# A change to a kernel

A Trainium2 kernel in raw Bass. Each change is traced through the code before it is run; then its result is given, and at the end why.

## The inputs

From the reference program:

~~~python
D_MODEL = 1024
BATCH = 1
SEQ = 256
DEPTH = 2
HEAD_DIM = 64
ROT_DIM = HEAD_DIM // 4
ROPE_THETA = 500000.0
DIL_GROUPS = ((128, 1), (512, 4), (2048, 16))
HEADS_PER_DIL_GROUP = 2
N_HEADS_A = len(DIL_GROUPS) * HEADS_PER_DIL_GROUP
N_HEADS_B = 6
N_HEADS_M = 4
MOBA_BLOCK = 256
MOBA_TOPK = 3
MOBA_Q_CHUNK = 32
N_MEM = 256
D_FF = 4 * D_MODEL
N_BRANCH = 3
WIDTH_A = N_HEADS_A * HEAD_DIM
WIDTH_A_OUT = HEADS_PER_DIL_GROUP * HEAD_DIM
WIDTH_B = N_HEADS_B * HEAD_DIM
WIDTH_M = N_HEADS_M * HEAD_DIM
D_IN = 3 * WIDTH_A + 3 * WIDTH_B + WIDTH_M + N_BRANCH * D_MODEL
RMS_EPS = 1e-6
NEG_INF = -1e30
DEPTH_2 = 1
GRID_W = 64
CTX_LEN = 256
MLA_HEADS = 8
QK_NOPE = 128
QK_ROPE = 64
V_DIM = 128
Q_LORA = 384
KV_LORA = 256
ROPE_BASE = 10000.0
ROPE_PAIRS = QK_ROPE // 4
Q_BLOCK = 128
ATTN_SCALE = (QK_NOPE + QK_ROPE) ** -0.5
MLA_WIDTH = MLA_HEADS * V_DIM
ML_HEADS = 4
ML_INNER = 1024
ML_HEAD_DIM = ML_INNER // ML_HEADS
QKV_BLOCK = 4
QKV_NBLK = ML_INNER // QKV_BLOCK
def setup_inputs(seed=0):
    out = dict(first_inputs(seed))
    for name, value in second_inputs(seed + 1).items():
        if name != "x":
            out[name + "_2"] = value
    return out
def setup_inputs(seed=0):
    import zlib
    import numpy as np
    out = dict(_drawn_inputs(seed))
    spreads = {}
    factors = {'norm_mix': 2.823,
     'norm_mem': 8.0,
     'ctx_2': 3.395,
     'b_mod_2': 3.679,
     'norm1_2': 8.0,
     'q_norm_2': 8.0,
     'w_uq_2': 3.277,
     'kv_norm_2': 8.0,
     'conv_b_2': 8.0,
     'w_gate_2': 2.681,
     'ml_norm_2': 47.966,
     'ml_skip_2': 8.0,
     'norm2_2': 8.0,
     'final_norm_2': 7.953}
    for name, (base, spread) in spreads.items():
        noise = np.random.default_rng([zlib.crc32(name.encode()), seed]).standard_normal(out[name].shape)
        drawn = base * np.exp(spread * noise) if base else spread * noise
        out[name] = jnp.asarray(drawn.astype(out[name].dtype))
    for name, factor in factors.items():
        out[name] = (out[name] * factor).astype(out[name].dtype)
    return out
~~~

## The kernel

This version passes the check below. Parts that the changes do not touch are left out, as marked.

~~~python
from contextlib import ExitStack
import numpy as np
import concourse.bass as bass
from concourse import mybir
ALU = mybir.AluOpType
ACT = mybir.ActivationFunctionType
F32 = mybir.dt.float32
F32R = mybir.dt.float32r
U32 = mybir.dt.uint32
AX_X = mybir.AxisListType.X
P = 128
D = 1024
T = 256
TT = T // P
KC = D // P
EPS = 1e-6
NEG = -1e30
DEPTH = 2
# ... lines 19 to 29 left out
MH, MD = 4, 256
# ... lines 31 to 36 left out
R = 8
UC, UN = 4, 512
UNITS1 = 64
R1 = 4
# ... lines 41 to 47 stand in the diff
MOD_STEPS = (51, 56, 60)
MOD_SUMS = 16 * len(WEIGHED)
LO_POOL = [(l, u) for l in range(DEPTH) for u in SPLIT if (l, u) not in LO_VECTOR]
def constants():
    p = np.arange(P)[:, None]
    c = np.arange(P)[None, :]
# ... lines 54 to 91 left out
    return at, np.ascontiguousarray(np.concatenate([np.asarray(a, np.float32) for a in parts.values()], 1))
# ... lines 93 to 95 left out
        first = jobs[-1]["first"] + len(jobs[-1]["heads"]) if jobs else 0
# ... lines 97 to 112 left out
NJ = len(JOBS)
NH = sum(len(job["heads"]) for job in JOBS)
GATE_PARTS = 8 * 6
def gate_parts(j, place):
    at = lambda slot: (2 * GATE_PARTS * slot + 2 * NJ + 1) // (2 * (2 * NJ + 1))
    slot = 2 * j + place if j < NJ else 2 * NJ
    if j == NJ and place == 0:
        return range(0)
    return range(at(slot), at(slot + 1))
def z_column(chunk):
    return P * chunk if chunk < 6 else (3 * WA + P * (chunk - 6) if chunk < 12 else COL_QM + P * (chunk - 12))
ROWS2 = []
for _name, _n in (("c_2", 8), ("c_ctx_2", 8), ("norm1_2", 8), ("q_norm_2", 3), ("kv_norm_2", 2),
# ... lines 126 to 133 stand in the diff
_XM, _Z, _GA, _GM = QL + KVL + PE2, QL + KVL + PE2 + D, QL + KVL + PE2 + 2 * D, QL + KVL + PE2 + 3 * D
IN_TILES = [(QL, KVL + PE2), (_XM, UN), (0, QL), (_Z, UN), (_XM + UN, UN), (_Z + UN, UN),
            (_GM, UN), (_GM + UN, UN), (_GA, UN), (_GA + UN, UN)]
U_IN = DEPTH * UNITS1
U_UQ = U_IN + 2 * len(IN_TILES)
U_UKV, U_OUT, U_EX = U_UQ + 4, U_UQ + 8, U_UQ + 12
U8 = U_EX
# ... lines 141 to 162 left out
        first = place[load[0]]
# ... lines 164 to 171 left out
def build(nc, w, out):
    at, _ = constants()
    start = {}
    with ExitStack() as ctx:
# ... lines 176 to 183 left out
        ring = sb("ring", [P, R, UC, UN])
        x = sb("x", [P, TT, D])
        xn = sb("xn", [P, TT, D])
        hT = sb("hT", [P, KC, T])
        consts = sb("consts", [P, sum(n for _, n in at.values())])
        rows1 = arena[0:48, 0:128]
        rows2 = arena[0:N_ROWS2, 128:256]
        cols = sb("cols", [P, 48 + N_ROWS2])
        g_feat = cols[:, 0:48].rearrange("p (i l c) -> p i l c", i=3, l=DEPTH)
# ... lines 193 to 203 left out
        def carve(first, *dims):
            n = int(np.prod(dims))
            v = arena[:, first:first + n]
            if len(dims) == 2:
                v = v.rearrange("p (a b) -> p a b", a=dims[0])
            if len(dims) == 3:
                v = v.rearrange("p (a b c) -> p a b c", a=dims[0], b=dims[1])
            return v
        ident = const("ident")
        z = carve(0, TT, D_IN)
# ... lines 214 to 219 stand in the diff
        PT = carve(18688, 2, 6, P)
        rope_a = carve(18688, TT, 384)
        rope_b = carve(19456, TT, 384)
        mod_acc = carve(25856, 3, UN)
        mod_slot = [carve(16384, UC, UN), xn[:, :, :].rearrange("p t (c n) -> p (t c) n", n=UN), carve(18432, UC, UN),
# ... lines 225 to 227 left out
        hT_hi = in_place("hT_hi", "hT", 0, [KC, T])
        hT_lo = in_place("hT_lo", "arena", 23808, [KC, T])
# ... lines 230 to 237 left out
        psum = ctx.enter_context(nc.psum_tensor("psum", [P, 8, UN], F32))
        DB = [psum[:, 2 * i:2 * i + 2, :] for i in range(4)]
        flat = [d.rearrange("p a b -> p (a b)") for d in DB]
        const_in = sem("const_in")
        late_in = sem("late_in")
        rest_in = sem("rest_in")
        cols_full = sem("cols_full")
        cols_sb = sem("cols_sb")
        x_in = sem("x_in")
        mem_in = sem("mem_in")
        sq_a = sem("sq_a")
# ... lines 249 to 254 stand in the diff
        slots_free = sem("slots_free")
        norm_a = sem("norm_a")
        norm_v = sem("norm_v")
        turn_full = sem("turn_full")
        turn_v = sem("turn_v")
        turn_a = sem("turn_a")
        turn_lo = sem("turn_lo")
# ... lines 262 to 352 left out
        junk = [xn_flat[:, 1024:1024 + MD], xn_flat[:, 0:MD]]
# ... lines 354 to 473 left out
        hid_a = sem("hid_a")
        hid_v = sem("hid_v")
# ... lines 476 to 482 stand in the diff
        HIGH_A = (3, 6, 9, 12, 13, 16, 17, 18)
        def scores(j):
            job = JOBS[j]
            wide = P * len(job["heads"][0][1])
            if len(job["heads"]) == 2:
                return DB[j % 2][:, :, 0:wide]
# ... lines 489 to 494 left out
        sums = rms[:, 0:4].rearrange("p (t n) -> p t n", t=TT)
# ... lines 496 to 506 left out
        def slot(u):
            s = ring_slot(u)
            return ring[:, s, :, :] if s < R else more_slots[s - R]
# ... lines 510 to 514 left out
        def landed(u):
            return slot_in[ring_slot(u)] if ring_slot(u) < R else more_in[ring_slot(u) - R]
        def slot_hi(u):
            return ring_hi[:, u % R1, :, :]
        def slot_lo(u):
            return ring_lo[:, u % R1, :, :]
        def unit_done(u):
            return R1 + u + 1
        def split_hi(act, l, u):
            act.wait_ge(slot_in[u % R1], l * (UNITS1 // R1) * 16 + 16 * (u // R1 + 1))
            act.wait_ge(slots_free, l * UNITS1 + unit_done(u - R1))
            c = SHORT.get(u, UC)
            act.activation(slot_hi(u)[:, 0:c, :], slot(u)[:, 0:c, :], ACT.Copy).then_inc(hi_sb, 1)
        def split2_hi(act, i):
            u, (c, n) = U_IN + i, SPLIT2[i]
            act.wait_ge(slot_in[u % R1], 16 * (u // R1 + 1))
            act.wait_ge(slots_free, unit_done(u - R1))
# ... lines 532 to 542 stand in the diff
        block = ctx.enter_context(nc.Block())
        def chunks(a):
            return a.rearrange("(c p) n -> p c n", p=P)
# ... lines 546 to 563 left out
        def sync_block2(sp, load):
# ... lines 565 to 582 left out
            def first_free(s):
# ... lines 584 to 600 left out
                elif s in (R + 8, R + 9):
                    sp.wait_ge(turn_full, FULL + 6)
                elif s == R + 10:
                    sp.wait_ge(slots_free, unit_done(U_OUT + 1))
# ... lines 605 to 608 left out
                elif s < R:
                    sp.wait_ge(slots_free, unit_done(U_OUT + s % R1))
# ... lines 611 to 627 left out
            for half in range(2):
                for load, held in EX_LATE[:2]:
                    if half:
                        sp.wait_ge(slots_free, unit_done(U_EX + held))
                    for i in load:
                        u, cs = U_EX + i, slice(half * D, half * D + D)
# ... lines 634 to 1150 left out
        def vector_block2(dve, x_features):
# ... lines 1152 to 1182 left out
            for i in range(6):
                v = q_lat[:, i, :] if i < 2 else kv_lat[:, i - 2, 0:KVL]
                n = v.shape[1]
                dve.tensor_tensor_reduce(out=xn_flat[:, 0:n], in0=v, in1=v, scale=1.0 / n, scalar=EPS, op0=ALU.mult, op1=ALU.add,
                                         accum_out=lat[:, 1, i:i + 1]).then_inc(lat_sq, 1)
# ... lines 1188 to 1340 left out
            def scale_gates(h0, t):
                cs = slice(MD * h0, MD * h0 + 2 * MD)
                dve.wait_ge(rows_in, 48)
                dve.tensor_tensor(zg[:, t, cs], zg[:, t, cs], ml_row[:, cs], ALU.mult).then_inc(zg_sb, 1)
# ... lines 1345 to 1377 left out
            def mask_rows(h):
# ... lines 1379 to 1382 left out
                for d in range(2):
                    g = psum[:, 2 + h % 2, d * T:(d + 1) * T].rearrange("p (t n) -> p t n", t=TT)
# ... lines 1385 to 1391 stand in the diff
                if h == MH - 2:
                    scale_gates(0, 0)
                    scale_gates(2, 0)
                if h == MH - 1:
                    head_means(slice(0, 4), 4)
# ... lines 1397 to 1403 left out
            def head_means(heads, ready):
                dve.wait_ge(hn_a, ready)
                dve.tensor_scalar(hst[:, 1, heads], hst[:, 0, heads], 1.0 / MD, EPS, ALU.mult, ALU.add).then_inc(mix_v, 1)
            def head_gates(h0, ready, mv):
                heads = slice(TT * h0, TT * h0 + 4)
                dve.wait_ge(hn_a, ready)
# ... lines 1410 to 1417 left out
            def head_sums(h0, mv):
                cs = slice(MD * h0, MD * h0 + 2 * MD)
                for t in range(TT):
                    dve.wait_ge(mix_v, mv)
                    dve.tensor_tensor(gated[:, t, cs], gated[:, t, cs], h_tok[:, t, cs], ALU.add).then_inc(mix_v, 1)
            def low_gated(half, src):
                k = slice(4 * half, 4 * half + 4)
                dve.tensor_tensor(gatedT_lo[half][:, :, :], src.rearrange("p (k t) -> p k t", k=4), hT_hi[:, k, :].bitcast(F32), ALU.subtract).then_inc(turn_lo, 1)
# ... lines 1426 to 1429 left out
            for h in range(MH):
# ... lines 1431 to 1437 left out
                if h == MH - 1:
                    scale_gates(2, 1)
                    dve.wait_ge(turn_a, TURN_A + 9)
# ... lines 1441 to 1474 left out
            for i, (t, half) in enumerate(((0, 0), (0, 1), (1, 0), (1, 1))):
                cs = slice(half * UN, (half + 1) * UN)
# ... lines 1477 to 1598 left out
        def scalar_block2(act):
            def high_parts(first, last):
                for i in range(first, last + 1):
                    split2_hi(act, i)
# ... lines 1603 to 1618 left out
            def x_squares(half):
                act.wait_ge(dn_x, 2 * (DEPTH - 1) + half + 1)
                act.wait_ge(h2_low, half + 1)
                for t in range(TT):
                    act.activation(psum[:, 4 + 2 * half + t, :], x[:, t, half * UN:(half + 1) * UN], ACT.Square,
                                   accum_out=part2[:, 0, t, half:half + 1]).then_inc(norm_a, 1)
# ... lines 1625 to 1701 left out
            for j in range(NJ2 + 1):
                if j in MAPS and MAPS[j][0]:
                    round_map(j)
                if j < NJ2:
# ... lines 1706 to 1708 left out
                    act.activation(prob[:, j % 2, :], psum[:, j % 2, :], ACT.Exp, scale=SCALE2, bias=nmx2[:, j:j + 1],
                                   accum_out=den2[:, j:j + 1]).then_inc(e2_sb, 1)
# ... lines 1711 to 1789 left out
            def square_half(t, half):
                act.activation(xn[:, t, half * UN:(half + 1) * UN], x[:, t, half * UN:(half + 1) * UN], ACT.Square,
                               accum_out=sums2[:, t, half:half + 1]).then_inc(norm_a, 1)
# ... lines 1793 to 1808 left out
            for t in range(TT):
                act.activation(aff[:, t, :], aff[:, t, :], ACT.Exp, bias=rst[:, 0, t:t + 1],
                               accum_out=rst[:, 1, t:t + 1]).then_inc(rt_a, 1)
            act.wait_ge(norm_v, NORM_V + 3)
            for t in range(TT):
                act.activation(xn[:, t, :].rearrange("p (k f) -> p k f", k=KC), x[:, t, :].rearrange("p (f k) -> p k f", k=KC), ACT.Copy,
                               scale=r_sq[:, t:t + 1]).then_inc(norm_a, 1)
# ... lines 1816 to 1856 left out
            act.activation(xn[:, 1, 0:UN], xn[:, 1, 0:UN], ACT.Copy, scale=stat[:, 1, 3:4]).then_inc(norm_a, 1)
        def squares_of(act, h):
            act.wait_ge(h_v, 8 * h + 8)
            for t in range(TT):
# ... lines 1861 to 1863 left out
                act.activation(junk[h // 2], h_tok[:, t, h * MD:(h + 1) * MD], ACT.Square, accum_out=hst[:, 0, i:i + 1]).then_inc(hn_a, 1)
# ... lines 1865 to 1877 left out
        def gpsimd_block2(pool):
# ... lines 1879 to 1891 left out
            for i in range(3):
# ... lines 1893 to 1896 left out
                for half in range(2):
                    cs = slice(4 * half, 4 * half + 4)
# ... lines 1899 to 1907 left out
            for half in range(2):
                cs = slice(4 * half, 4 * half + 4)
# ... lines 1910 to 1917 left out
            pool.wait_ge(sl_full, 3)
            pool.dma_start(last_row, w["final_norm_2"].partition_broadcast(P)).then_inc(rows_in, 16)
# ... lines 1920 to 1942 stand in the diff
                            sp.dma_start(rows2[a:a + n, :], rows_of(w[name])).then_inc(late_in, 16)
                    if l + 1 == DEPTH and u == 53:
# ... lines 1945 to 1951 left out
                    if u in MOD_LOADS:
# ... lines 1953 to 1955 left out
                        elif q == 2:
                            sp.wait_ge(mod_sb, 16 * WEIGHED.index((l, 1)) + 4 * slots[-1] + 4)
                        for j in slots:
                            c0 = UN * (4 * q + j)
                            sp.dma_start(mod_slot[j], w["w_mod_2"][0].rearrange("(h c p) n -> h p c n", h=DEPTH, p=P)[l, :, :, c0:c0 + UN])\
                              .then_inc(mod_in if j < 2 else rest_in, 16)
            sync_block2(sp, load)
        @block.tensor
        def _(pe):
# ... lines 1965 to 1978 stand in the diff
                    pe.wait_ge(slot_in[u % R1], l * (UNITS1 // R1) * 16 + 16 * (u // R1 + 1))
            def product(dst, lhsT, k0, u, nk=UC, n=UN, start=True, stop=True, first=0):
                for k in range(nk):
                    last = pe.matmul(dst, lhsT(k0 + k), slot(u)[:, first + k, 0:n],
                                     start=start and k == 0, stop=stop and k == nk - 1)
                return last
            def split_product(dst, hi, lo, k0, u, nk=UC, start=True, stop=True, first=0, n=UN):
                for k in range(nk):
                    w_hi, w_lo = slot_hi(u)[:, first + k, 0:n], slot_lo(u)[:, first + k, 0:n]
                    pe.matmul(dst, lo(k0 + k), w_hi, start=start and k == 0, stop=False)
                    pe.matmul(dst, hi(k0 + k), w_lo, start=False, stop=False)
                    last = pe.matmul(dst, hi(k0 + k), w_hi, start=False, stop=stop and k == nk - 1)
                return last
# ... lines 1992 to 2005 left out
            def keep_busy(bank, count):
                for _ in range(count):
                    pe.matmul(psum[:, bank, 0:P], ident, ident, start=True, stop=True)
            def tokens(a, t):
                return lambda k: a[:, k, t * P:(t + 1) * P]
# ... lines 2011 to 2016 left out
            def half_to_features(src, half, part=lambda v, k: v[:, k * P:(k + 1) * P]):
                for k in range(4):
                    for t in range(TT):
                        last = pe.transpose(flat[2 + half][:, k * T + t * P:k * T + (t + 1) * P],
                                            part(src[:, t, :], 4 * half + k), ident)
                last.then_inc(turn_full, 1)
            def to_features(src, part=lambda v, k: v[:, k * P:(k + 1) * P]):
                for half in range(2):
                    half_to_features(src, half, part)
            def first_unit():
                for k in range(UC):
                    pe.wait_ge(turn_lo, k + 1)
                    pe.wait_ge(lo_v, k + 1)
                    for t in range(TT):
# ... lines 2031 to 2052 stand in the diff
                        pe.wait_ge(turn_lo, 4 * (kh + 1))
                        split_unit(DB[n], hT_hi, hT_lo, u, kh, l)
                        continue
                    pe.wait_ge(turn_lo, l * 18 + 4 * (kh + 1))
                    if u == 1:
                        pe.wait_ge(mod_add, 3 * l)
                        pe.wait_ge(dn_x, 2 * l)
# ... lines 2060 to 2066 stand in the diff
                    pe.wait_ge(z_sb, l * 10 + (2, 4, 6)[n - 2])
                    split_tile(DB[n % 2], hT_hi, hT_lo, 2 * n, l)
                pe.wait_ge(mem_g, 2 * KC * (l + 1))
                pe.wait_ge(z_sb, l * 10 + 8)
                split_tile(DB[1], memT_hi, memT_lo, MEM_UNIT, l)
# ... lines 2072 to 2175 left out
                for i, (n, kh) in enumerate(first):
                    pe.wait_ge(turn_lo, l * 18 + 10 + 4 * (kh + 1))
# ... lines 2178 to 2194 left out
                for kg in range(8):
                    pe.wait_ge(u_lo, l * 8 + kg + 1)
                    for n in range(2):
# ... lines 2198 to 2216 left out
                        for q in range(3):
# ... lines 2218 to 2223 left out
                            pe.wait_ge(rest_in, 16 + l * 96 + 32 * (q + 1))
                            if (l, q) in WEIGHED:
                                pe.wait_ge(mod_sb, 16 * WEIGHED.index((l, q)) + 16)
# ... lines 2227 to 2229 left out
                            else:
                                for k in range(UC):
                                    for j in range(4):
                                        last = pe.matmul(psum[32 * j:32 * j + 32, 4 + q, :], silu_c[:, l, k, :], mod_slot[j][:, k, :],
                                                         start=k == 0, stop=k == UC - 1)
                            last.then_inc(mod_full, 1)
                        if l + 1 == DEPTH and u == 56:
                            pe.wait_ge(mod_add, 3 * l + 1)
                            for i in range(4):
                                last = pe.transpose(psum[:, 7, i * P:(i + 1) * P], modrow[:, mod_at[0], i * P:(i + 1) * P], ident)
                            last.then_inc(mt_full, 1)
# ... lines 2241 to 2251 stand in the diff
            def ctx_steps(u):
                if u == 52:
                    dve.wait_ge(norm_a, 2)
                    dve.tensor_scalar(stat[:, :, 1:2], stat[:, :, 0:1], 1.0 / D, EPS, ALU.mult, ALU.add).then_inc(norm_v, 1)
# ... lines 2256 to 2268 left out
            def turned(m, half):
                i = 2 * (1 - m) + half
                dve.wait_ge(turn_full, FULL + 1 + i)
# ... lines 2272 to 2277 left out
                dve.tensor_tensor(hT2_lo[:, k, f], flat[2 + half].rearrange("p (k t) -> p k t", k=4), hT2_hi[:, k, f].bitcast(F32),
                                  ALU.subtract).then_inc(h2_low, 1)
            def weigh_squares(half):
                for t in range(TT):
                    dve.wait_ge(norm_a, 7 + 2 * half + t)
                    v = psum[:, 4 + 2 * half + t, :]
                    dve.tensor_tensor_reduce(out=v, in0=v, in1=final_sq[:, half * UN:(half + 1) * UN], scale=1.0 / D, scalar=0.0,
                                             op0=ALU.mult, op1=ALU.add, accum_out=part2[:, 1, t, half:half + 1]).then_inc(norm_v, 1)
            def x_scale():
# ... lines 2287 to 2289 left out
                dve.tensor_scalar(var2[:, 0:2], total2[:, 0:2], 1.0 / D, EPS, ALU.mult, ALU.add).then_inc(norm_v, 1)
# ... lines 2291 to 2295 left out
                dve.wait_ge(norm_v, 10)
                dve.tensor_scalar(xn[:, 0, :], x[:, 0, :], r2[:, 2:3], None, ALU.mult).then_inc(norm_v, 1)
# ... lines 2298 to 2317 stand in the diff
                dve.tensor_scalar(means, means, 1.0 / D, EPS, ALU.mult, ALU.add).then_inc(r_v, 1)
                dve.wait_ge(sq_a, l * 11 + 7)
# ... lines 2320 to 2330 left out
                def z_tile(n):
                    dve.wait_ge(slots_free, l * UNITS1 + unit_done((2, 3, 5, 7, 9)[n]))
                    for t in range(TT):
                        dve.tensor_scalar(z[:, t, n * UN:(n + 1) * UN], DB[n % 2][:, t, :], r_x[:, t:t + 1], None, ALU.mult)\
                           .then_inc(z_sb, 1)
# ... lines 2336 to 2342 stand in the diff
                    for k in range(4):
                        c, gain = 4 * half + k, g_feat[:, 1, l, 4 * half + k:4 * half + k + 1]
                        if k == 0:
                            dve.wait_ge(mem_g, 2 * KC * l + KC * half + 4)
                        dve.scalar_tensor_tensor(out=memT_lo[:, c, :], in0=flat[2 + half][:, k * T:(k + 1) * T], scalar=gain,
                                                 in1=memT_hi[:, c, :].bitcast(F32), op0=ALU.mult, op1=ALU.subtract).then_inc(mem_g, 1)
# ... lines 2349 to 2371 left out
                for t in range(TT):
                    dve.tensor_scalar(kv_mem[:, t, :], DB[1][:, t, :], r_mem[:, t:t + 1], None, ALU.mult).then_inc(kv_sb, 1)
                dve.wait_ge(km_full, l + 1)
                dve.tensor_copy(kmT[:, :, :], DB[1][:, 0, :].rearrange("p (c t) -> p c t", c=2)).then_inc(km_sb, 1)
                def low_output(i):
# ... lines 2377 to 2379 left out
                    dve.tensor_tensor(oT_lo[rows, job["out"], q], flat[2][rows, 768:768 + P], oT_hi[rows, job["out"], q].bitcast(F32),
                                      ALU.subtract).then_inc(o_lo, 1)
                for j, job in enumerate(JOBS):
# ... lines 2383 to 2393 left out
                    for h in range(nh):
# ... lines 2395 to 2397 left out
                        dve.tensor_tensor_reduce(out=o, in0=s_in, in1=mask, scale=-HD ** -0.5, scalar=3e38, op0=ALU.add,
                                                 op1=ALU.min, accum_out=lowest[:, c0 + h:c0 + h + 1]).then_inc(s_v, 1)
# ... lines 2400 to 2408 left out
                def low_y(half):
                    dve.wait_ge(turn_a, l * 18 + 9 + half)
# ... lines 2411 to 2457 left out
                for n in range(8):
# ... lines 2459 to 2462 left out
                    dve.tensor_scalar(r, DB[n % 2][:, :, :], 0.0, None, ALU.max).then_inc(relu_sb, 1)
# ... lines 2464 to 2512 left out
                for n in range(2):
# ... lines 2514 to 2517 left out
                    if n == 0 and l + 1 < DEPTH:
                        low_half(0, g_feat[:, 0, l + 1, :], (l + 1) * 18)
# ... lines 2520 to 2522 left out
                        weigh_squares(n)
            x_scale()
# ... lines 2525 to 2576 stand in the diff
                act.wait_ge(r_v, l * 7 + 2)
                act.activation(roots, means, ACT.Sqrt).then_inc(sq_a, 1)
                high_parts(5 if l == 0 else 4, 14)
                for b in range(4):
                    nb = 4 if b < 3 else 2
                    act.wait_ge(qk_full, l * 4 + b + 1)
                    act.activation(qkT[:, 4 * b:4 * b + nb, :],
                                   flat[(2, 3, 0, 2)[b]][:, 0:nb * T].rearrange("p (k t) -> p k t", k=nb), ACT.Copy).then_inc(qk_sb, 1)
                def gates(parts):
                    for p in parts:
# ... lines 2587 to 2594 left out
                        act.activation(z[:, t, COL_GATE + g * UN:COL_GATE + (g + 1) * UN], DB[3][:, t, :], ACT.Tanh,
                                       scale=half_r[:, t:t + 1]).then_inc(g_tanh, 1)
                for j in range(NJ + 1):
                    if j < NJ:
                        nh, c0 = len(JOBS[j]["heads"]), JOBS[j]["first"]
                        act.wait_ge(s_v, l * NH + c0 + nh)
                        for h in range(nh):
                            act.activation(scores(j)[:, h, :], weights_of(j)[:, h, :], ACT.Exp, bias=lowest[:, c0 + h:c0 + h + 1],
                                           scale=-1.0, accum_out=den[:, c0 + h:c0 + h + 1]).then_inc(e_sb, 1)
                    gates(gate_parts(j, 0))
                    if j >= 1:
# ... lines 2606 to 2610 left out
                        act.activation(PT[:, i % 2, 0:nb, :], flat[2][:, 0:nb * P].rearrange("p (b q) -> p b q", b=nb),
                                       ACT.Copy).then_inc(t_sb, 1)
                    gates(gate_parts(j, 1))
                    if j >= 1:
                        rows = slice(job["heads"][0][0], job["heads"][-1][0] + HD)
                        act.wait_ge(o_full, l * NJ + j)
                        act.activation(oT_hi[rows, job["out"], job["t"] * P:(job["t"] + 1) * P], flat[2][rows, 768:768 + P],
                                       ACT.Copy).then_inc(o_sb, 1)
# ... lines 2619 to 2625 stand in the diff
                high_y(0)
                high_parts(29, 30)
# ... lines 2628 to 2639 stand in the diff
                for n in range(8):
                    high_parts(37 + 2 * n, min(38 + 2 * n, 50))
                    act.wait_ge(u_full, l * 8 + n + 1)
                    act.activation(uT_hi[:, 4 * n:4 * n + 4, :], flat[2 + n % 2].rearrange("p (k t) -> p k t", k=4),
                                   ACT.Copy).then_inc(u_sb, 1)
                high_parts(51, 52)
                if l + 1 == DEPTH:
                    act.wait_ge(rows_in, 16)
                    for t in range(TT):
                        act.activation(ctx_junk[t], ctx_x[:, t, :], ACT.Square, accum_out=stat[:, t, 0:1]).then_inc(norm_a, 1)
# ... lines 2650 to 2654 left out
                if l + 1 == DEPTH:
                    act.wait_ge(norm_v, 2)
                    for t in range(TT):
                        act.activation(ctx_x[:, t, :], ctx_x[:, t, :], ACT.Copy, scale=stat[:, t, 3:4]).then_inc(norm_a, 1)
                high_parts(56, UNITS1 - 1)
            scalar_block2(act)
        @block.gpsimd
# ... lines 2662 to 2669 stand in the diff
                for u in [u for m, u in LO_POOL if m == l]:
                    split_lo(pool, l, u)
                    if l + 1 == DEPTH and u == 49:
                        early_loads(pool)
            gpsimd_block2(pool)
_NAMES = ["x", "mem", "norm_mix", "w_in", "w_out", "norm_mem", "w_mem_kv", "norm_mlp", "w_up", "w_down", "norm_final",
# ... lines 2676 to 2678 left out
def kernel(**inputs):
    import concourse.bacc as bacc
    from concourse.bass_utils import run_bass_kernel_spmd
# ... lines 2682 to 2687 stand in the diff
        views[name] = nc.dram_tensor(f"in_{name}", a.shape, mybir.dt.from_np(a.dtype), kind="ExternalInput").ap()
    out = nc.dram_tensor("out_y", (1, T, D), F32, kind="ExternalOutput").ap()
    build(nc, views, out)
    result = run_bass_kernel_spmd(nc, [{f"in_{name}": a for name, a in arrays.items()}], core_ids=[0])
    return result.results[0]["out_y"]
~~~

## The check

Each version is built for the chip and then run in the instruction-level simulator with its race detector on. The run must end, and the outputs must be finite and agree with the reference within bounds. A version can fail by a data race, a semaphore race, a deadlock, NaN or inf, wrong values, a read of memory that it has not written, or a refusal by the build. The simulator fills memory that was never written with NaN and refuses most reads of bytes that still belong to an earlier tile.

## Change 1, to the kernel above

~~~diff
--- before.py
+++ after.py
@@ -41,7 +41,7 @@
 MEM_UNIT = 10
 SPLIT = list(range(UNITS1))
 SHORT = {25: 2, 27: 2}
-LO_VECTOR = [(l, u) for l in range(DEPTH) for u in SPLIT if (l == 0 and u < 2) or (u >= 50 and u % 4 == 2)]
+LO_VECTOR = [(l, u) for l in range(DEPTH) for u in SPLIT if (l == 0 and u < 3) or (u >= 50 and u % 4 == 2)]
 WEIGHED = [(l, q) for l in range(DEPTH) for q in (1, 2)]
 MOD_LOADS = {40: (0, (0,)), 43: (0, (1,)), 52: (0, (3,)), 53: (0, (2,)), 55: (1, (0, 1)), 56: (1, (2,)), 57: (1, (3,)),
              58: (2, (0, 1)), 60: (2, (2, 3))}
@@ -126,8 +126,9 @@
                   ("conv_w_2", 40), ("conv_b_2", 8), ("ml_skip_2", 8), ("norm_final", 8)):
     ROWS2.append((_name, sum(r[2] for r in ROWS2), _n))
 N_ROWS2 = sum(r[2] for r in ROWS2)
-N_LATE = 2 + len(ROWS2)
+N_LATE = 3 + len(ROWS2)
 PIECES = UC - 1
+EXTRA = PIECES + 1
 def rows_of(a):
     names = " ".join("abcd"[:len(a.shape) - 1])
     return a.rearrange(f"{names} (k p) -> ({names} k) p", p=P)
@@ -214,6 +215,8 @@
         qkT = carve(11264, 14, T)
         mem_tok = carve(21760, TT, D)
         mem_sq = carve(18688, TT, D)
+        x_sq = carve(16384, TT, D)
+        xT = xn[:, :, :].rearrange("p t (c n) -> p (t c) n", n=T)
         kv_mem = carve(14848, TT, 2 * WM)
         kmT = carve(15872, 2, T)
         S = carve(16384, 3, 768)
@@ -249,6 +252,7 @@
         r_v = sem("r_v")
         slot_in = [sem(f"slot_in{i}") for i in range(R)]
         first_in = slot_in[R1:R1 + PIECES]
+        half_in = slot_in[R1 + PIECES]
         hi_sb = sem("hi_sb")
         lo_v = sem("lo_v")
         lo_p = sem("lo_p")
@@ -476,7 +480,7 @@
         ht_full = sem("ht_full")
         ye_sb = sem("ye_sb")
         sc_full = sem("sc_full")
-        FULL = 8 * DEPTH
+        FULL = 8 * DEPTH - 2
         PJ = (0, 1, 3, 0, 1, 3)
         TILE_A = (2, 5, 11, 15)
         TILE_B = 8
@@ -532,11 +536,11 @@
             act.activation(slot_hi(u)[:, 0:c, 0:n], slot(u)[:, 0:c, 0:n], ACT.Copy).then_inc(hi_sb, 1)
         def split2_lo(pool, i):
             u, (c, n) = U_IN + i, SPLIT2[i]
-            pool.wait_ge(hi_sb, PIECES + DEPTH * len(SPLIT) + i + 1)
+            pool.wait_ge(hi_sb, EXTRA + DEPTH * len(SPLIT) + i + 1)
             pool.tensor_tensor(slot_lo(u)[:, 0:c, 0:n], slot(u)[:, 0:c, 0:n], slot_hi(u)[:, 0:c, 0:n].bitcast(F32), ALU.subtract)\
                 .then_inc(lo_p, 1)
         def split_lo(eng, l, u):
-            eng.wait_ge(hi_sb, PIECES + l * len(SPLIT) + SPLIT.index(u) + 1)
+            eng.wait_ge(hi_sb, EXTRA + l * len(SPLIT) + SPLIT.index(u) + 1)
             done = lo_v if (l, u) in LO_VECTOR else lo_p
             c = SHORT.get(u, UC)
             eng.tensor_tensor(slot_lo(u)[:, 0:c, :], slot(u)[:, 0:c, :], slot_hi(u)[:, 0:c, :].bitcast(F32), ALU.subtract).then_inc(done, 1)
@@ -1385,7 +1389,7 @@
                     dve.tensor_tensor(masked[:, d, :, :], g, masks[d].unsqueeze(1).to_broadcast([P, TT, P]), ALU.add).then_inc(dec_v, 1)
             def low_out(i):
                 u = U_OUT + i
-                dve.wait_ge(hi_sb, PIECES + DEPTH * len(SPLIT) + u - U_IN + 1)
+                dve.wait_ge(hi_sb, EXTRA + DEPTH * len(SPLIT) + u - U_IN + 1)
                 dve.tensor_tensor(slot_lo(u), slot(u), slot_hi(u).bitcast(F32), ALU.subtract).then_inc(lo_v, 1)
             def weights(h):
                 low_out(h)
@@ -1920,23 +1924,31 @@
         @block.sync
         def _(sp):
             sp.sem_inc(slots_free, R1)
+            sp.dma_start(cols[:, 0:16], w["gain_cols"]).then_inc(const_in, 16)
             sp.dma_start(consts[:, 0:P], w["consts"][:, 0:P]).then_inc(const_in, 16)
             def gain_rows(i, name, done):
                 sp.dma_start(rows1[16 * i:16 * i + 16, :], w[name].rearrange("l (c p) -> (l c) p", p=P)).then_inc(done, 16)
-            gain_rows(0, "norm_mix", const_in)
             def load(u, src, done):
                 sp.wait_ge(slots_free, done)
                 c, n = src.shape[1], src.shape[2]
                 dst = slot(u)[:, 0:c, 0:n]
                 sp.dma_start(dst, src).then_inc(landed(u), 16)
+            x_src = w["x_t"].rearrange("(c p) t -> p c t", p=P)
             for l in range(DEPTH):
                 for u, src in enumerate(layer_units(l)):
                     if l == 0 and u == 0:
                         for k in range(UC):
                             sp.dma_start(slot(0)[:, k, :], src[:, k, :]).then_inc(first_in[k] if k < PIECES else landed(0), 16)
                         continue
+                    if l == 0 and u == 1:
+                        for half in range(2):
+                            cs = slice(2 * half, 2 * half + 2)
+                            sp.dma_start(slot(1)[:, cs, :], src[:, cs, :]).then_inc(landed(1) if half else half_in, 16)
+                        sp.dma_start(xT[:, 4:8, :], x_src[:, 4:8, :]).then_inc(rest_in, 16)
+                        continue
                     load(u, src, l * UNITS1 + u + 1)
                     if l == 0 and u == R1 - 1:
+                        gain_rows(0, "norm_mix", late_in)
                         gain_rows(1, "norm_mem", late_in)
                         gain_rows(2, "norm_mlp", late_in)
                         for name, a, n in ROWS2:
@@ -1965,14 +1977,14 @@
             def unit_ready(u, l=0):
                 if u >= U_EX:
                     s, rounds = EX_ARRIVAL[u - U_EX]
-                    before = U8 // R1 if s < R1 else 1 if s < R1 + PIECES or s in (R + 13, R + 14) else 8 if s == R + 15 else 0
+                    before = U8 // R1 if s < R1 else 1 if s < R or s == R + 14 else 2 if s == R + 13 else 8 if s == R + 15 else 0
                     pe.wait_ge(slot_in[s] if s < R else more_in[s - R], 16 * (rounds + before))
                 elif u >= U_OUT:
-                    pe.wait_ge(lo_v, PIECES + len(LO_VECTOR) + u - U_OUT + 1)
+                    pe.wait_ge(lo_v, EXTRA + len(LO_VECTOR) + u - U_OUT + 1)
                 elif u >= U_IN:
                     pe.wait_ge(lo_p, len(LO_POOL) + u - U_IN + 1)
                 elif (l, u) in LO_VECTOR:
-                    pe.wait_ge(lo_v, PIECES + LO_VECTOR.index((l, u)) + 1)
+                    pe.wait_ge(lo_v, EXTRA + LO_VECTOR.index((l, u)) + 1)
                 elif (l, u) in LO_POOL:
                     pe.wait_ge(lo_p, LO_POOL.index((l, u)) + 1)
                 else:
@@ -2031,22 +2043,25 @@
                         last = split_product(DB[0][:, t, :], tokens(hT_hi, t), tokens(hT_lo, t), k, 0, nk=1, first=k,
                                              start=k == 0, stop=False)
                 last.then_inc(slots_free, 1)
+            def second_unit():
+                for half in range(2):
+                    pe.wait_ge(lo_v, UC + half + 1)
+                    for t in range(TT):
+                        last = split_product(DB[1][:, t, :], tokens(hT_hi, t), tokens(hT_lo, t), 2 * half, 1, nk=2, first=2 * half,
+                                             start=half == 0, stop=False)
+                last.then_inc(slots_free, 1)
             def late_rows():
                 pe.wait_ge(late_in, 16 * N_LATE)
                 pe.transpose(psum[:, 4, 128:128 + 48], rows1[:, :], ident[0:48, 0:48])
                 pe.transpose(psum[:, 4, 176:176 + N_ROWS2], rows2[:, :], ident[0:N_ROWS2, 0:N_ROWS2]).then_inc(cols_full, 1)
             pe.wait_ge(const_in, 32)
-            pe.transpose(psum[:, 7, 0:16], rows1[0:16, :], ident[0:16, 0:16]).then_inc(cols_full, 1)
-            pe.wait_ge(x_in, 16)
-            half_to_features(x, 0)
-            keep_busy(6, 4)
+            keep_busy(6, 5)
             first_unit()
-            pe.wait_ge(rest_in, 16)
-            half_to_features(x, 1)
+            second_unit()
             for l in range(DEPTH):
                 for u, (n, kh) in enumerate(((0, 0), (1, 0), (0, 1), (1, 1))):
                     if l == 0:
-                        if u == 0:
+                        if u < 2:
                             continue
                         if u == 2:
                             late_rows()
@@ -2060,7 +2075,7 @@
                         half_to_features(x, 1)
                     split_unit(DB[n], hT_hi, hT_lo, u, kh, l)
                 if l == 0:
-                    pe.wait_ge(cols_sb, 2)
+                    pe.wait_ge(cols_sb, 1)
                 pe.wait_ge(mem_in, 32)
                 to_features(mem_tok)
                 for n in range(2, 5):
@@ -2241,11 +2256,12 @@
             tensor_block2(pe, unit_ready, product, tokens, tile_of, to_features, split_product, keep_busy)
         @block.vector
         def _(dve):
-            def low_half(half, gain, ready):
+            def low_half(half, gain, ready, features=None):
                 for k in range(4):
                     if k % 2 == 0:
                         dve.wait_ge(turn_a, ready + k + 2)
-                    dve.scalar_tensor_tensor(out=hT_lo[:, 4 * half + k, :], in0=flat[2 + half][:, k * T:(k + 1) * T],
+                    src = flat[2 + half][:, k * T:(k + 1) * T] if features is None else features[:, 4 * half + k, :]
+                    dve.scalar_tensor_tensor(out=hT_lo[:, 4 * half + k, :], in0=src,
                                              scalar=gain[:, 4 * half + k:4 * half + k + 1],
                                              in1=hT_hi[:, 4 * half + k, :].bitcast(F32), op0=ALU.mult, op1=ALU.subtract)\
                        .then_inc(turn_lo, 1)
@@ -2298,20 +2314,23 @@
             def low_piece(k):
                 dve.wait_ge(hi_sb, k + 1)
                 dve.tensor_tensor(slot_lo(0)[:, k, :], slot(0)[:, k, :], slot_hi(0)[:, k, :].bitcast(F32), ALU.subtract).then_inc(lo_v, 1)
-            dve.wait_ge(cols_full, 1)
-            dve.tensor_copy(cols[:, 0:16], psum[:, 7, 0:16]).then_inc(cols_sb, 1)
-            dve.wait_ge(cols_sb, 1)
-            low_piece(0)
-            low_half(0, g_feat[:, 0, 0, :], 0)
-            for k in range(1, UC):
+            dve.wait_ge(const_in, 32)
+            for k in range(UC):
+                dve.wait_ge(turn_a, k + 1)
+                dve.scalar_tensor_tensor(out=hT_lo[:, k, :], in0=xT[:, k, :], scalar=g_feat[:, 0, 0, k:k + 1],
+                                         in1=hT_hi[:, k, :].bitcast(F32), op0=ALU.mult, op1=ALU.subtract).then_inc(turn_lo, 1)
                 low_piece(k)
-            split_lo(dve, 0, 1)
+            for half in range(2):
+                cs = slice(2 * half, 2 * half + 2)
+                dve.wait_ge(hi_sb, UC + half + 1)
+                dve.tensor_tensor(slot_lo(1)[:, cs, :], slot(1)[:, cs, :], slot_hi(1)[:, cs, :].bitcast(F32), ALU.subtract).then_inc(lo_v, 1)
             for l in range(DEPTH):
-                low_half(1, g_feat[:, 0, l, :], l * 18 + 4)
+                low_half(1, g_feat[:, 0, l, :], l * 18 + 4, None if l else xT)
                 if l == 0:
-                    dve.wait_ge(cols_full, 2)
+                    split_lo(dve, 0, 2)
+                    dve.wait_ge(cols_full, 1)
                     dve.tensor_copy(cols[:, 16:48 + N_ROWS2], psum[:, 4, 144:176 + N_ROWS2]).then_inc(cols_sb, 1)
-                    dve.wait_ge(cols_sb, 2)
+                    dve.wait_ge(cols_sb, 1)
                 dve.wait_ge(sq_a, l * 11 + 6)
                 dve.tensor_reduce(means[:, 0:TT], sums, AX_X, ALU.add).then_inc(r_v, 1)
                 dve.wait_ge(r_v, l * 7 + 1)
@@ -2336,7 +2355,7 @@
                 z_tile(0)
                 z_tile(1)
                 for half in range(2):
-                    dve.wait_ge(turn_full, l * 8 + 3 + half)
+                    dve.wait_ge(turn_full, l * 8 + 1 + half)
                     for k in range(4):
                         c, gain = 4 * half + k, g_feat[:, 1, l, 4 * half + k:4 * half + k + 1]
                         dve.tensor_scalar(memT_hi[:, c, :], flat[2 + half][:, k * T:(k + 1) * T], gain, None, ALU.mult).then_inc(mem_g, 1)
@@ -2525,52 +2544,61 @@
             vector_block2(dve, lambda half: turned(0, half))
         @block.scalar
         def _(act):
-            def high_half(half, gain, full):
-                act.wait_ge(turn_full, full)
+            def high_half(half, gain, full, features=None):
+                if features is None:
+                    act.wait_ge(turn_full, full)
+                else:
+                    act.wait_ge(rest_in, 16)
                 for k in range(4):
-                    act.activation(hT_hi[:, 4 * half + k, :], flat[2 + half][:, k * T:(k + 1) * T], ACT.Copy,
+                    src = flat[2 + half][:, k * T:(k + 1) * T] if features is None else features[:, 4 * half + k, :]
+                    act.activation(hT_hi[:, 4 * half + k, :], src, ACT.Copy,
                                    scale=gain[:, 4 * half + k:4 * half + k + 1]).then_inc(turn_a, 1)
-            def squares_half(half, into):
+            def squares_half(half, into, junk=xn):
                 for t in range(TT):
-                    act.activation(xn[:, t, half * UN:(half + 1) * UN], x[:, t, half * UN:(half + 1) * UN], ACT.Square, accum_out=into[:, t, half:half + 1])\
+                    act.activation(junk[:, t, half * UN:(half + 1) * UN], x[:, t, half * UN:(half + 1) * UN], ACT.Square, accum_out=into[:, t, half:half + 1])\
                        .then_inc(sq_a, 1)
-            x_src = w["x"].rearrange("b (t p) d -> p (b t) d", p=P)
-            act.dma_start(x[:, :, 0:UN], x_src[:, :, 0:UN]).then_inc(x_in, 16)
-            act.dma_start(x[:, :, UN:D], x_src[:, :, UN:D]).then_inc(rest_in, 16)
+            act.dma_start(xT[:, 0:4, :], w["x_t"].rearrange("(c p) t -> p c t", p=P)[:, 0:4, :]).then_inc(x_in, 16)
             act.wait_ge(cleared, 1)
             act.activation(rden[:, 0:1], silu_c[:, 0, 0, 0:1], ACT.Tanh).then_inc(silu_t, 1)
             def high_piece(k):
                 act.wait_ge(first_in[k] if k < PIECES else slot_in[0], 16)
                 act.activation(slot_hi(0)[:, k, :], slot(0)[:, k, :], ACT.Copy).then_inc(hi_sb, 1)
-            high_piece(0)
-            act.wait_ge(cols_sb, 1)
-            high_half(0, g_feat[:, 0, 0, :], 1)
-            for k in range(1, UC):
+            act.wait_ge(const_in, 32)
+            act.wait_ge(x_in, 16)
+            for k in range(UC):
+                act.activation(hT_hi[:, k, :], xT[:, k, :], ACT.Copy, scale=g_feat[:, 0, 0, k:k + 1]).then_inc(turn_a, 1)
                 high_piece(k)
+            for half in range(2):
+                cs = slice(2 * half, 2 * half + 2)
+                act.wait_ge(slot_in[1] if half else half_in, 16)
+                act.activation(slot_hi(1)[:, cs, :], slot(1)[:, cs, :], ACT.Copy).then_inc(hi_sb, 1)
+            high_half(1, g_feat[:, 0, 0, :], 0, xT)
+            act.wait_ge(slot_in[2], 16)
+            act.dma_start(x[:, :, :], w["x"].rearrange("b (t p) d -> p (b t) d", p=P)).then_inc(x_in, 16)
             for l in range(DEPTH):
                 def high_parts(first, last):
                     for u in range(first, last + 1):
                         split_hi(act, l, u)
                 if l == 0:
-                    high_parts(1, 2)
+                    high_parts(2, 3)
+                    act.wait_ge(x_in, 32)
+                    squares_half(0, sums, x_sq)
+                    squares_half(1, sums, x_sq)
+                    high_parts(4, 4)
                 else:
                     high_parts(0, 1)
-                    high_half(0, g_feat[:, 0, l, :], l * 8 + 1)
+                    high_half(0, g_feat[:, 0, l, :], l * 8 - 1)
                     high_parts(2, 2)
                     act.wait_ge(dn_x, 2 * l)
                     high_parts(3, 3)
-                high_half(1, g_feat[:, 0, l, :], l * 8 + 2)
-                if l == 0:
-                    high_parts(3, 3)
-                squares_half(0, sums)
-                squares_half(1, sums)
-                if l == 0:
-                    high_parts(4, 4)
+                    high_half(1, g_feat[:, 0, l, :], l * 8)
+                    squares_half(0, sums)
+                    squares_half(1, sums)
                 act.wait_ge(mem_in, 32)
                 for t in range(TT):
                     act.activation(mem_sq[:, t, :], mem_tok[:, t, :], ACT.Square, accum_out=means[:, TT + t:TT + t + 1]).then_inc(sq_a, 1)
                 if l == 0:
-                    act.wait_ge(cols_sb, 2)
+                    act.wait_ge(cols_sb, 1)
                     for i, name in enumerate(("c_2", "c_ctx_2")):
                         act.activation(silu_c[:, :, :, i], col2[name].rearrange("p (l c) -> p l c", l=DEPTH), ACT.Tanh, scale=0.5)\
                            .then_inc(silu_t, 1)
@@ -2619,7 +2647,7 @@
                     if j >= 1:
                         split_hi(act, l, 14 + j)
                 def high_y(half):
-                    act.wait_ge(turn_full, l * 8 + 5 + half)
+                    act.wait_ge(turn_full, l * 8 + 3 + half)
                     act.activation(hT_hi[:, 4 * half:4 * half + 4, :], flat[2 + half].rearrange("p (k t) -> p k t", k=4), ACT.Copy,
                                    scale=0.5).then_inc(turn_a, 1)
                 high_parts(28, 28)
@@ -2628,12 +2656,12 @@
                 high_parts(31, 31)
                 high_y(1)
                 high_parts(32, 33)
-                high_half(0, g_feat[:, 2, l, :], l * 8 + 7)
+                high_half(0, g_feat[:, 2, l, :], l * 8 + 5)
                 high_parts(34, 34)
                 act.wait_ge(wo_x, l * 2 + 1)
                 squares_half(0, sums2)
                 high_parts(35, 35)
-                high_half(1, g_feat[:, 2, l, :], l * 8 + 8)
+                high_half(1, g_feat[:, 2, l, :], l * 8 + 6)
                 act.wait_ge(wo_x, l * 2 + 2)
                 squares_half(1, sums2)
                 high_parts(36, 36)
@@ -2662,8 +2690,7 @@
         def _(pool):
             pool.memset(silu_c[:, :, :, :], 0.0).then_inc(cleared, 1)
             pool.memset(mod_acc, 0.0).then_inc(cleared, 1)
-            pool.wait_ge(rest_in, 16)
-            pool.wait_ge(slot_in[2], 16)
+            pool.wait_ge(slot_in[3], 16)
             pool.dma_start(mem_tok, w["mem"].rearrange("b (t p) d -> p (b t) d", p=P)).then_inc(mem_in, 16)
             pool.dma_start(consts[:, P:], w["consts"][:, P:]).then_inc(mem_in, 16)
             for l in range(DEPTH):
@@ -2682,6 +2709,8 @@
     arrays = {name: np.ascontiguousarray(inputs[name]) for name in _NAMES}
     arrays["w_proj"] = np.concatenate([np.asarray(inputs["w_proj_" + m]) for m in "abm"], 1)
     arrays["consts"] = constants()[1]
+    arrays["x_t"] = np.ascontiguousarray(np.asarray(inputs["x"])[0].T)
+    arrays["gain_cols"] = np.ascontiguousarray(np.asarray(inputs["norm_mix"]).reshape(16, P).T)
     nc = bacc.Bacc("TRN2", target_bir_lowering=False, num_devices=1, dynamic_dma_scratch_size=8192)
     views = {}
     for name, a in arrays.items():
~~~

### Trace

1. The hunks, in order.
- `LO_VECTOR` takes unit (0,2) from `LO_POOL`.
- `N_LATE` goes from 2 to 3 plus the rows; `EXTRA = PIECES + 1` = 4.
- `x_sq` is arena 16384 to 18432; `xT` is a view of `xn`, [P, 8, 256].
- `half_in = slot_in[7]`; `FULL` goes from 16 to 14.
- `split_lo`, `split2_lo` and `low_out` use `EXTRA` for `hi_sb`.
- SP: `gain_cols` goes to `cols[:, 0:16]`, unit 1 loads in halves, the second half of `xT` goes on `rest_in`, and `gain_rows(0)` moves to `late_in`.
- `unit_ready`: new `before` counts, `EXTRA` for `lo_v`.
- PE: no opening x transposes in layer 0, `second_unit` on DB[1] (banks 2, 3), `keep_busy(6, 5)`, `cols_sb` 1.
- DVE: hT_lo from xT, unit 1 in halves, `split_lo(dve, 0, 2)`, `cols_full` 1, renumbered `turn_full`.
- ACT: hT_hi from xT, x loaded late, squares into `x_sq`, `turn_full` renumbered.
- Pool waits `slot_in[3]` instead of `rest_in` and `slot_in[2]`.
- Host: `x_t` and `gain_cols`.

2. `hi_sb` and `lo_v`. ACT increments `hi_sb` four times for unit 0, twice for unit 1, then once per unit: unit 2 makes 7, unit 3 makes 8. `split_lo(dve, 0, 2)` waits for 4+2+1 = 7, and Pool's first unit (0,3) waits for 8. For (1,0) the wait is 4+64+1 = 69, and layer 0 leaves 66 - 2 + 4 = 68 before it. On DVE, `lo_v` gets 4, then 2, then 1 for (0,2). `unit_ready(2)` waits for `EXTRA + 2 + 1` = 7. `second_unit` waits for 5 and 6. U_OUT uses `EXTRA + len(LO_VECTOR)`, which grows with the tuple. These agree.

3. `turn_full`. Layer 0 now produces mem 1, 2; y 3, 4; mlp 5, 6. The waits at l = 0 are `l * 8 + 1 + half` (1, 2), `+ 3 + half` (3, 4), and 5, 6. Layer 1 produces x 7, 8, then 9 to 14. Its waits are `l * 8 - 1` = 7, `l * 8` = 8, then 9, 10, 11, 12, 13, 14. `FULL` = 14 is the total, so the second block's offsets still fit.

4. `turn_a`, `turn_lo`, `sq_a`. ACT makes four `turn_a` in the piece loop and four in `high_half(1, ...)`, the former eight. DVE waits k+1, then 6 and 8 from `low_half(1, ..., 4, xT)`. DVE gives eight `turn_lo`; PE waits 1 to 4, then 8. `sq_a` still gets four squares and two mem sums before the wait for 6. Nothing shifts in layer 1.

5. Are the loads seen before they are read? `xT[:, 0:4]` comes by ACT's DMA, with `act.wait_ge(x_in, 16)` before the first activation. `xT[:, 4:8]` comes by SP on `rest_in`, and `high_half` with features waits 16 there. DVE reads xT itself with no DMA wait, but each read follows a `turn_a` wait whose increment came after ACT's wait, so the order carries. Gains: ACT and DVE both wait `const_in` 32, and the two DMAs on it sum to exactly 32. The Trainium skill's DMA page says only the full count proves landing; the full sum is what is waited for.

6. `x_in` now serves two DMAs. Can the second complete the first wait? ACT issues the x load after passing its own 16, so no mixture is possible; then `x_in` 32 precedes the squares. DVE and PE touch x later: DVE waits `sq_a` 6, which follows the squares. `rest_in` 16 is waited on by ACT long before the first mod load; SP reaches u = 40 only through `slots_free`, which depends on that ACT work. `slot_in[7]` gets its next increment in the second block, likewise later. No semaphore race shows.

7. The counts added to semaphores reused later. `half_in` gives slot 7 one round, matched by `1 if s < R`. Slot 1 still receives one round for unit 1 through `landed(1)`. `s == R + 13` moves from 1 to 2, which fits a reuse of `x_in`, now two rounds instead of one; the `more_in` list is left out, so that alias is not proven.

8. Pool. `pool.wait_ge(slot_in[3], 16)`: can unit 7's load confuse it? That load needs `slots_free` 8, thus PE's unit 3, thus Pool's own (0,3). It is ordered after. mem_tok needs no longer wait for `rest_in`: it lies at 21760 to 23808, apart from xn.

9. Numbers in `second_unit`. half 0: k0 = 0, first = 0, nk = 2, start on k = 0. half 1: k0 = 2, first = 2, start false. Each t has its own bank, 2 or 3, so `first_mm` clears only that sum, and the second half adds to it. The skipped `u < 2` leaves (0,1) and (1,1) to finish. One `slots_free` increment per unit remains. hT rows 0 to 3 were waited for in `first_unit`.

10. Bank 4 and columns. `late_rows` writes 128:176 and 176 onward; DVE copies from 144 to `cols[:, 16:...]`, so the DMA'd 0:16 is untouched. `rows1[0:16]` is still filled, with `late_in` summing to 3 + rows. `to_features(mem_tok)` waits `cols_sb` 1 before overwriting bank 4. Bank 6 from `keep_busy` has no reader, and its next writer is PE. The removed x transposes leave no bank reader behind.

11. Buffers. xT shares xn. Layer 0's first squares would have overwritten xn while DVE may still be reading xT; they go to `x_sq` instead. The next printed writer of xn, `squares_half(0, sums2)`, waits `wo_x`, after the attention that consumed hT_lo. `x_sq` at 16384 to 18432 clears kmT (ends 16384), mem_sq (starts 18688), mem_tok and hT_lo. S and mod_slot[0] lie over it, but DVE passes `sq_a` 6 before S, and mod loads start at u = 40. Whether an omitted `in_place` view overlaps cannot be read, but a DVE writer after `sq_a` 6 is ordered.

12. Deadlock. ACT runs four pieces, both halves of unit 1, the xT half, `slot_in[2]`, x, units 2 and 3, the squares, then unit 4 needing `slots_free` 5. PE's `first_unit` needs only the piece loops of ACT and DVE, so 5 arrives. DVE waits `cols_full` after `split_lo(0, 2)`; PE's `late_rows` precedes its wait for unit 2, and needs only SP's loads, issued after unit 3 with no blocking wait. ACT's `cols_sb` 1 follows. No cycle.

13. Operands and values. ACT reads SBUF fp32 with a [P,1] scale; DVE's two SBUF inputs both start at partition 0, so the quadrant hazard in the skill's VectorE page does not arise. `x_t` viewed as `(c p) t` puts feature 128c+p at (p, c), the transpose formerly made. `reshape(16, P).T` gives column 8l+c, as `g_feat` reads.

14. Nothing found fails. The riskiest new access is xT in xn beside the squares' scratch, closed by `squares_half(0, sums, x_sq)`; the residual risk is the unseen alias behind `R + 13`. The forecast is a pass.

Verdict before the run: it passes the check (chance of passing: 88 in 100).

### Result

The version passed the check. It also gave the right result on a Trainium2 chip.

## Why change 1 passed

A near version failed with a data race:

~~~text
RaceCondition: Single-core race (core 0)
READ(ring) without proper synchronization with prior op WRITE(ring) that updates slot_in0 to 640, but this READ only waited on slot_in0 >= 624. The prior op is SDMA packets on HWDGE queue of SP (qSPDynamicHW) engines 0,1,2,3,4,5,6,7,8,9,10,11,12,13,14,15 (#206 on engine 0).
Prior Instruction I-453 :  SP DMACopy wait:S[slots_free]>=157 out=[dt.float32@ring_set:[[16384, 128], [512, 4], [1, 512]]] in=[dt.float32@in_w_out_2_set:[[1024, 128], [131072, 4], [1, 512]]] queue=qSPDynamicHW mode=Copy oob_is_err=True cce_op=AluOpType.bypass single_packet=False ant_dge_precooked=True  update:S[slot_in0]+=16
[cut]
~~~

From that version to this one:

~~~diff
--- before.py
+++ after.py
@@ -1390,5 +1390,5 @@
             def low_out(i):
                 u = U_OUT + i
-                dve.wait_ge(hi_sb, PIECES + DEPTH * len(SPLIT) + u - U_IN + 1)
+                dve.wait_ge(hi_sb, EXTRA + DEPTH * len(SPLIT) + u - U_IN + 1)
                 dve.tensor_tensor(slot_lo(u), slot(u), slot_hi(u).bitcast(F32), ALU.subtract).then_inc(lo_v, 1)
             def weights(h):
~~~

The easiest place to break is the count on `hi_sb` far from the edited start. Unit 1 is now copied in two halves, so ACT adds one increment that every later wait must include: `EXTRA = PIECES + 1` is 4.

By the code, layer 0 gives 4 + 2 + 62 = 68 and layer 1 gives 64, so 132 stand before the second block. `U_OUT` is 156 and `U_IN` 128, so unit 156 brings the count to 161. `low_out(0)` waits for 4 + 128 + 28 + 1 = 161, which is ACT's copy of unit 156. That copy follows `act.wait_ge(slot_in[u % R1], 16 * (u // R1 + 1))`, or `slot_in[0]` at 640.

The near version kept `PIECES` there and waited for 160, which unit 155's copy meets. The message fits: the unsynchronised write updates `slot_in0` to 640 after waiting `slots_free` 157, the load of unit 156, while the reader knew only 624, the round of unit 152. The part of the message shown does not name the reader. The only line that differs is the wait in `low_out`, and of its calls only `low_out(0)` reads the slot of unit 156, so the reader is its `slot(u)`. The rule, that the read needs a wait that proves the load complete, comes from the message. Before the change unit 1 gave one increment, so `PIECES` was right.

The trace in hindsight. The forecast was right. Step 2 decided most of it: it counted the added `hi_sb` increment and the shifted wait for (1,0), 69 after 68. It did not carry the count to `low_out`, where 161 against 160 separates this version from the near one; step 1 only listed that line, and the `U_OUT` remark in step 2 concerns `lo_v`. Step 14 named xT in xn as the riskiest access instead. Step 7 left the `R + 13` alias open because `more_in` is not printed, and step 11 left unseen `in_place` views; the simulator pass settles both for the check, and the chip result is reported right too.

To carry over. When one load's split becomes several increments of a shared counting semaphore, recompute every later wait on that semaphore, including those in distant helpers such as `low_out`, and confirm that each names the increment that follows its own load.
